# A change to a kernel

A Trainium2 kernel in Tile for eight cores. Each change is traced through the code before it is run; then its result is given, and at the end why.

## The inputs

From the reference program:

~~~python
D_MODEL = 1024
BATCH = 1
SEQ = 512
DEPTH = 2
CHUNK = 64
N_A_LAYERS = DEPTH // 2
N_B_LAYERS = DEPTH - N_A_LAYERS
MIX_WIDTH = D_MODEL
MEM_TOKENS = 256
MEM_HEADS = 4
MEM_WIDTH = D_MODEL // 4
MEM_HEAD_DIM = MEM_WIDTH // MEM_HEADS
A_WIDTH = MIX_WIDTH - MEM_WIDTH
A_HEADS = 4
A_HEAD_DIM = A_WIDTH // A_HEADS
A_CONV = 4
B_HEAD_DIM = 64
B_HEADS = A_WIDTH // B_HEAD_DIM
B_WIDTH = B_HEADS * B_HEAD_DIM
BAND_CHUNKS = 9
BAND = BAND_CHUNKS * CHUNK
KV_PAD = BAND - CHUNK
MAX_REL = 128
REL_SIZE = MAX_REL + CHUNK
D_FF = ((8 * D_MODEL // 3 + 127) // 128) * 128
FFN_CONV = 3
A_IN = 4 * A_WIDTH + 2 * A_HEADS + MEM_WIDTH
B_IN = B_WIDTH + MEM_WIDTH
EPS = 1e-6
kernel_name = "yoco_mlstm_chunkband_memxattn_convffn"
_drawn_inputs = setup_float32
def setup_float32(seed: int = 0) -> dict:
    key = jax.random.key(0)
    ks = jax.random.split(key, 24)
    f32 = jnp.float32
    def nrm(k, shape, scale):
        return jax.random.normal(k, shape, f32) * scale
    gate_b = jnp.concatenate([
        nrm(ks[5], (N_A_LAYERS, A_HEADS), 0.1),
        jnp.linspace(3.0, 6.0, A_HEADS, dtype=f32)[None, :] + nrm(ks[6], (N_A_LAYERS, A_HEADS), 0.1),
    ], axis=-1)
    return {
        "x": nrm(ks[0], (BATCH, SEQ, D_MODEL), 1.0),
        "mem": nrm(ks[1], (BATCH, MEM_TOKENS, D_MODEL), 1.0),
        "norm_mix_g": 1.0 + nrm(ks[2], (DEPTH, D_MODEL), 0.1),
        "norm_ffn_g": 1.0 + nrm(ks[3], (DEPTH, D_MODEL), 0.1),
        "a_w_in": nrm(ks[4], (N_A_LAYERS, D_MODEL, A_IN), D_MODEL ** -0.5),
        "a_gate_b": gate_b,
        "a_conv_w": nrm(ks[7], (N_A_LAYERS, A_CONV, 2 * A_WIDTH), A_CONV ** -0.5),
        "a_conv_b": nrm(ks[8], (N_A_LAYERS, 2 * A_WIDTH), 0.02),
        "a_head_g": 1.0 + nrm(ks[9], (N_A_LAYERS, A_WIDTH), 0.1),
        "a_w_out": nrm(ks[10], (N_A_LAYERS, MIX_WIDTH, D_MODEL), MIX_WIDTH ** -0.5),
        "kv_norm_g": 1.0 + nrm(ks[11], (D_MODEL,), 0.1),
        "w_kv": nrm(ks[12], (D_MODEL, 2 * B_WIDTH), D_MODEL ** -0.5),
        "b_w_in": nrm(ks[13], (N_B_LAYERS, D_MODEL, B_IN), D_MODEL ** -0.5),
        "b_rel_bias": nrm(ks[14], (N_B_LAYERS, B_HEADS, REL_SIZE), 0.5),
        "b_w_out": nrm(ks[15], (N_B_LAYERS, MIX_WIDTH, D_MODEL), MIX_WIDTH ** -0.5),
        "mem_w_kv": nrm(ks[16], (DEPTH, D_MODEL, 2 * MEM_WIDTH), D_MODEL ** -0.5),
        "ffn_w_up": nrm(ks[17], (DEPTH, D_MODEL, 2 * D_FF), D_MODEL ** -0.5),
        "ffn_conv_w": nrm(ks[18], (DEPTH, FFN_CONV, D_FF), FFN_CONV ** -0.5),
        "ffn_conv_b": nrm(ks[19], (DEPTH, D_FF), 0.02),
        "ffn_w_down": nrm(ks[20], (DEPTH, D_FF, D_MODEL), D_FF ** -0.5),
        "final_g": 1.0 + nrm(ks[21], (D_MODEL,), 0.1),
    }
def setup_float32(seed=0):
    import zlib
    import numpy as np
    out = dict(_drawn_inputs(seed))
    spreads = {}
    factors = {'a_conv_b': 7.497, 'kv_norm_g': 2.909, 'ffn_conv_b': 4.31}
    for name, (base, spread) in spreads.items():
        noise = np.random.default_rng([zlib.crc32(name.encode()), seed]).standard_normal(out[name].shape)
        drawn = base * np.exp(spread * noise) if base else spread * noise
        out[name] = __import__('jax').numpy.asarray(drawn.astype(out[name].dtype))
    for name, factor in factors.items():
        out[name] = (out[name] * factor).astype(out[name].dtype)
    return out
def setup_inputs():
    return {k: jnp.asarray(v).astype(jnp.bfloat16) for k, v in setup_float32(0).items()}
~~~

## The kernel

This version passes the check below.

~~~python
import math
import ml_dtypes
import numpy as np
import concourse.bass as bass
from concourse import mybir
BF = mybir.dt.bfloat16
F32 = mybir.dt.float32
ACT = mybir.ActivationFunctionType
ALU = mybir.AluOpType
AX = mybir.AxisListType
GROUPS = [list(range(8))]
ALL = ("core_a", "core_b", "hbm")
EPS = 1e-6
NEG = -1e30
FT = (128, 128, 96)
FO = (0, 128, 256)
def input_shard_spec():
    return {
        "b_rel_bias": (None, ("core_a", "core_b"), None),
        "ffn_conv_w": (None, None, ALL),
        "ffn_conv_b": (None, ALL),
        "a_head_g": (None, ALL),
    }
def _tables():
    t = np.zeros((128, 6, 128), np.float32)
    s = np.arange(128)
    t[:, 0] = np.eye(128)
    t[:, 1] = np.eye(128)[::-1]
    t[:, 2] = 1.0
    t[:96, 3, :96] = 1.0
    t[:, 4] = np.where(s[:, None] <= s[None, :], 0.0, NEG)
    t[:, 5] = np.where(s[:, None] <= s[None, :], 1.0, 0.0)
    f = np.stack([t[:, 0], t[:, 5]], 1)
    t = t[:, :5].astype(ml_dtypes.bfloat16)
    c = np.zeros((128, 5), np.float32)
    c[:96, 0] = 1.0
    c[96:, 1] = 1.0
    c[:, 2] = EPS
    c[:, 3] = 1.0
    c[:, 4] = math.log(EPS / 2)
    return t, f, c
def kernel(tc, ins, outs):
    nc = tc.nc
    out = outs[0]
    tab_np, tabf_np, col_np = _tables()
    tab_d = nc.inline_tensor(tab_np, name="tab_d")
    tabf_d = nc.inline_tensor(tabf_np, name="tabf_d")
    col_d = nc.inline_tensor(col_np, name="col_d")
    edram = nc.dram_tensor("edram", [2, 640], BF)
    def after(a, b):
        tc.add_manual_dep(a.ins, b.ins.name,
                          mybir.DependencyInfo(mybir.DependencyClass.Sync, mybir.DependencyReason.DATA),
                          reason="load pacing")
    with tc.sbuf_pool(name="sb", bufs=1) as sb, tc.sbuf_pool(name="wk", bufs=2) as wk, \
            tc.psum_pool(name="ps", bufs=7) as psp, \
            tc.psum_pool(name="pw", bufs=1) as pwp, \
            tc.manual_schedule(engines={mybir.EngineType.PE, mybir.EngineType.Activation, mybir.EngineType.DVE}), nc.allow_non_contiguous_dma(reason="weights"):
        early_cm = tc.sbuf_pool(name="early", bufs=1)
        where = [early_cm.__enter__()]
        def st(shape, dt, name, pool=None, **kw):
            return (pool or where[0]).tile(shape, dt, name=name, **kw)
        def bank(name, dt=F32):
            return psp.tile([128, 512 if dt == F32 else 1024], dt, name=name, tag="ps")
        def act(o, i, f, bias=0.0, scale=1.0, **kw):
            return nc.scalar.activation(o, i, f, bias=bias, scale=scale, **kw)
        def mm(o, l, r, start, stop):
            return nc.tensor.matmul(o, l, r, start=start, stop=stop, skip_group_check=True)
        pending = []
        def ld(o, i, gate=None, paced=False):
            d = nc.sync.dma_start(out=o, in_=i)
            if gate is not None:
                after(d, gate)
            if paced:
                if len(pending) >= 2:
                    after(d, pending[-2])
                pending.append(d)
            return d
        stt = nc.vector.scalar_tensor_tensor
        tt = nc.vector.tensor_tensor
        x_in = ins["x"][0]
        xt = [st([128, 1024], BF, f"xt{i}") for i in range(4)]
        consts = st([128, 5, 128], BF, "consts", sb)
        ident, anti, ones, onesE, tri = (consts[:, i] for i in range(5))
        for i in range(4):
            ld(xt[i][:], x_in[i * 128:(i + 1) * 128, :])
        grow = st([6, 1024], BF, "grow")
        nc.scalar.dma_start(out=consts[:, 0], in_=tab_d[:, 0])
        nc.scalar.dma_start(out=grow[0:2], in_=ins["norm_mix_g"][:])
        nc.scalar.dma_start(out=grow[2:4], in_=ins["norm_ffn_g"][:])
        nc.gpsimd.dma_start(grow[4:5], ins["kv_norm_g"][:].rearrange("(o n) -> o n", o=1))
        nc.gpsimd.dma_start(grow[5:6], ins["final_g"][:].rearrange("(o n) -> o n", o=1))
        cols = st([128, 5], F32, "cols", sb)
        nc.gpsimd.dma_start(cols[:], col_d[:])
        ft = st([128, 2, 128], F32, "ft")
        nc.gpsimd.dma_start(ft[:], tabf_d[:])
        identf, trif = ft[:, 0], ft[:, 1]
        nc.gpsimd.dma_start(consts[:, 1:5], tab_d[:, 1:5])
        epsc = st([128, 1], F32, "epsc", sb)[:]
        nc.vector.memset(epsc, EPS)
        zt = st([128, 512], BF, "zt", sb)
        nc.vector.memset(zt[:], 0.0)
        zr = st([128, 512], F32, "zr")
        nc.vector.memset(zr[:], 0.0)
        onesf = st([128, 128], F32, "onesf")
        nc.vector.memset(onesf[:], 1.0)
        onesr = st([1, 512], BF, "onesr")
        nc.vector.memset(onesr[:], 1.0)
        wps = pwp.tile([128, 512], F32, name="wps")
        def warm(n):
            for _ in range(n):
                mm(wps[:], zt[:, 0:128], zt[:], True, True)
        pid = nc.sync.partition_id()
        pr = pid // 2
        half = pid % 2
        aw = ins["a_w_in"][0].rearrange("(k p) n -> p k n", p=128)
        wm = st([128, 8, 64], BF, "wm")
        wgt = st([128, 8, 2], BF, "wgt")
        wq = st([128, 8, 256], BF, "wq")
        wk_ = st([128, 8, 256], BF, "wk_")
        wv = st([128, 8, 96], BF, "wv")
        wo = st([128, 8, 96], BF, "wo")
        crow = st([5, 2, 192], BF, "crow")
        brow = st([1, 2, 192], BF, "brow")
        gb = st([128, 2], BF, "gb")
        ld(wq[:], aw[:, :, bass.ds(pr * 192, 256)])
        for q in range(2):
            ld(crow[0:4, q], ins["a_conv_w"][0, :, bass.ds(q * 768 + pr * 192, 192)])
            ld(brow[:, q], ins["a_conv_b"][:, bass.ds(q * 768 + pr * 192, 192)])
        ld(wgt[:, :, 0:1], aw[:, :, bass.ds(3072 + pr, 1)])
        ld(wgt[:, :, 1:2], aw[:, :, bass.ds(3076 + pr, 1)])
        for q in range(2):
            ld(gb[:, q:q + 1], ins["a_gate_b"][0:1, bass.ds(q * 4 + pr, 1)].to_broadcast([128, 1]))
        ld(wk_[:], aw[:, :, bass.ds(768 + pr * 192, 256)])
        memt = st([128, 2, 1024], BF, "memt")
        ld(memt[:], ins["mem"][0].rearrange("(i p) n -> p i n", p=128))
        wmk = st([128, 8, 128], BF, "wmk")
        wmv = st([128, 8, 64], BF, "wmv")
        for l in range(2):
            mw = ins["mem_w_kv"][l].rearrange("(k p) n -> p k n", p=128)
            ld(wmk[:, :, l * 64:l * 64 + 64], mw[:, :, bass.ds(pr * 64, 64)])
            ld(wmv[:, :, l * 32:l * 32 + 32], mw[:, :, bass.ds(256 + pid * 32, 32)])
        ld(wm[:], aw[:, :, bass.ds(3080 + pr * 64, 64)])
        ld(wv[:], aw[:, :, bass.ds(1536 + pid * 96, 96)])
        ld(wo[:], aw[:, :, bass.ds(2304 + pid * 96, 96)])
        xo = st([64, 1024], BF, "xo")
        ld(xo[:], x_in[bass.ds(pid * 64, 64), :])
        hg = st([96, 1], BF, "hg")
        ld(hg[:], ins["a_head_g"][0].rearrange("(c o) -> c o", o=1))
        etab = st([1, 2, 192], BF, "etab")
        ext = st([1, 2, 640], BF, "ext")
        etf = st([1, 2, 192], F32, "etf")
        ld(etab[:, 0], ins["b_rel_bias"][0, bass.ds(half, 1), :])
        ld(etab[:, 1], ins["b_rel_bias"][0, 2:3, :])
        frow = st([8, 352], BF, "frow")
        ld(frow[0:6], ins["ffn_conv_w"][:].rearrange("l t c -> (l t) c"))
        ld(frow[6:8], ins["ffn_conv_b"][:])
        wup = [None, None]
        wdn = [None, None]
        def load_up(l, gate=None):
            wup[l] = st([128, 8, 704], BF, f"wup{l}", sb if l == 0 else None)
            uw = ins["ffn_w_up"][l].rearrange("(k p) n -> p k n", p=128)
            for a in range(2):
                ld(wup[l][:, a * 4:a * 4 + 4, 352:704], uw[:, a * 4:a * 4 + 4, bass.ds(2816 + pid * 352, 352)],
                   gate, True)
            for a in range(2):
                ld(wup[l][:, a * 4:a * 4 + 4, 0:352], uw[:, a * 4:a * 4 + 4, bass.ds(pid * 352, 352)], gate, True)
        def load_dn(l, j, gate=None):
            if j == 0:
                wdn[l] = [sb.tile([128, 8, 1024], BF, name=f"wdn{l}{q}", tag=f"wdn{q}") for q in range(3)]
            dw = ins["ffn_w_down"][l].rearrange("(r x) n -> x r n", x=352)
            for r0 in (0, 2, 4, 6):
                ld(wdn[l][j][:FT[j], r0:r0 + 2], dw[FO[j]:FO[j] + FT[j], r0:r0 + 2, :], gate, True)
        ts = nc.vector.tensor_scalar
        tset = st([128, 1], F32, "tset", sb)
        act(tset[:], epsc, ACT.Sqrt)
        warm(20)
        hT = st([128, 8, 512], BF, "hT")
        ssx = st([128, 4], F32, "ssx")
        rx = st([128, 4], F32, "rx")
        tp = [bank(f"tp{j}", BF) for j in range(4)]
        def xsum(i):
            junk = wk.tile([128, 1024], BF, name="junk")
            if i != 1:
                act(junk[:], xt[i][:], ACT.Square, scale=1.0 / 32, accum_out=ssx[:, i:i + 1])
            else:
                stt(junk[:], xt[i][:], 1.0 / 1024, xt[i][:], ALU.mult, ALU.mult, accum_out=ssx[:, i:i + 1])
        def xroot(i):
            act(rx[:, i:i + 1], ssx[:, i:i + 1], ACT.Sqrt, bias=epsc)
        def xtr(i):
            nc.vector.reciprocal(rx[:, i:i + 1], rx[:, i:i + 1])
            xs = wk.tile([128, 1024], BF, name="xs")
            nc.vector.tensor_scalar_mul(xs[:], xt[i][:], rx[:, i:i + 1])
            for k in range(8):
                c = (k % 2) * 512 + i * 128
                nc.tensor.transpose(tp[k // 2][:, c:c + 128], xs[:, k * 128:(k + 1) * 128], ident)
        xsum(0)
        xsum(1)
        xroot(0)
        xsum(2)
        xroot(1)
        xtr(0)
        warm(3)
        xsum(3)
        xroot(2)
        xtr(1)
        warm(3)
        gallf = st([128, 8, 6], F32, "gallf", sb)
        pt = bank("pt", BF)
        for k in range(8):
            nc.tensor.transpose(pt[:, k * 6:k * 6 + 6], grow[:, k * 128:(k + 1) * 128], ident[0:6, 0:6])
        nc.vector.tensor_copy(gallf[:], pt[:, 0:48].rearrange("p (k g) -> p k g", k=8))
        xtr(2)
        xroot(3)
        act(tset[:], epsc, ACT.Exp)
        warm(3)
        xtr(3)
        for k in range(8):
            src = tp[k // 2][:, (k % 2) * 512:(k % 2) * 512 + 512]
            if k in (1, 3, 5):
                act(hT[:, k], src, ACT.Identity, scale=gallf[:, k, 0:1])
            else:
                nc.vector.tensor_scalar_mul(hT[:, k], src, gallf[:, k, 0:1])
        def proj(w, c0, c1, name, src, ps=None, p0=0):
            n = c1 - c0
            ps = bank(name) if ps is None else ps
            for k in range(8):
                mm(ps[p0:p0 + n], w[:, k, c0:c1], src(k), k == 0, k == 7)
            return ps
        hsrc = lambda k: hT[:, k, :]
        qk = []
        xcs = []
        wqk2 = st([128, 8, 128], BF, "wqk2")
        nc.gpsimd.tensor_copy(wqk2[:, :, 0:64], wq[:, :, 128:192])
        nc.gpsimd.tensor_copy(wqk2[:, :, 64:128], wk_[:, :, 128:192])
        hgh = st([96, 1], F32, "hgh")
        nc.gpsimd.tensor_scalar_mul(hgh[:], hg[:], 0.5)
        def pq_block(b):
            ps = proj((wq, wk_, wqk2)[b], 0, 128, "pq", hsrc)
            xc = st([128, 512], BF, f"xc{b}")
            nc.scalar.copy(xc[:], ps[:])
            xcs.append(xc)
        def conv_block(b):
            xc = xcs[b]
            py = bank("py")
            for j, s in enumerate((0, 1, 2, 3)):
                mm(py[:, s:], dgw[:, b, 3 - s], xc[:, 0:512 - s], j == 0, False)
            if b < 2:
                mm(py[:], brow[:, b, 0:128], onesr[:], False, True)
            else:
                mm(py[0:64], brow[:, 0, 128:192], onesr[:], False, True)
                mm(py[64:128], brow[:, 1, 128:192], onesr[:], False, True)
            th = wk.tile([128, 512], BF, name="th")
            act(th[:], py[:], ACT.Tanh, scale=0.5)
            if b < 2:
                z = st([128, 512], BF, f"qk{b}")
                stt(z[:], th[:], 1.0, py[:], ALU.add, ALU.mult)
                qk.append(z)
            else:
                for h in range(2):
                    z = st([64, 512], BF, f"qk{b + h}")
                    sl = slice(h * 64, h * 64 + 64)
                    stt(z[:], th[sl], 1.0, py[sl], ALU.add, ALU.mult)
                    qk.append(z)
        pq_block(0)
        pg = bank("pg")
        for i in range(4):
            for k in range(8):
                mm(pg[:, i * 2:i * 2 + 2], hT[:, k, i * 128:(i + 1) * 128], wgt[:, k], k == 0, k == 7)
        gt = st([128, 8, 4], F32, "gt")
        gi, gf, e1, lf, pl, aa = (gt[:, i] for i in range(6))
        pgv = pg[:, 0:8].rearrange("p (i g) -> p g i", g=2)
        tt(gf, pgv[:, 1], gb[:, 1:2].to_broadcast([128, 4]), ALU.add)
        stt(e1, gf, -1.0, gf, ALU.mult, ALU.min)
        act(e1, e1, ACT.Exp)
        act(e1, e1, ACT.Ln, bias=cols[:, 3:4])
        tt(gi, pgv[:, 0], gb[:, 0:1].to_broadcast([128, 4]), ALU.add)
        cwf = st([128, 3, 4], F32, "cwf")
        pt = bank("pt", BF)
        for b, (q, c0, n, p0) in enumerate(((0, 0, 128, 0), (1, 0, 128, 0), (0, 128, 64, 0), (1, 128, 64, 64))):
            bb = min(b, 2)
            nc.tensor.transpose(pt[p0:p0 + n, bb * 4:bb * 4 + 4], crow[0:4, q, c0:c0 + n], ident[0:4, 0:4])
        nc.vector.tensor_copy(cwf[:], pt[:, 0:12].rearrange("p (b t) -> p b t", b=3))
        dgw = st([128, 3, 4, 128], BF, "dgw")
        def build_dg(b):
            for t_ in range(4):
                nc.vector.tensor_scalar_mul(dgw[:, b, t_], ident, cwf[:, b, t_:t_ + 1])
        build_dg(0)
        act(tset[:], epsc, ACT.Tanh)
        stt(lf, gf, 0.0, e1, ALU.min, ALU.subtract)
        nc.vector.memset(pl[:, 0:1], 0.0)
        for i in range(1, 4):
            tt(pl[:, i:i + 1], pl[:, i - 1:i], lf[:, i - 1:i], ALU.add)
        build_dg(1)
        pq_block(1)
        pF = bank("pF")
        nc.tensor.matmul(pF[:, 0:4], trif, lf, start=True, stop=False, skip_group_check=True)
        nc.tensor.matmul(pF[:, 0:4], onesf[:], pl, start=False, stop=True, skip_group_check=True)
        Fc = gt[:, 6]
        nc.vector.tensor_copy(Fc, pF[:, 0:4])
        tt(aa, gi, Fc, ALU.subtract)
        acol = gt[:, 7]
        nc.vector.tensor_scalar_add(acol, aa, math.log(0.25 / math.sqrt(192.0)))
        dga = st([128, 4, 128], F32, "dga")
        dgf = st([128, 4, 128], F32, "dgf")
        for dst, col in ((dga, aa), (dgf, Fc)):
            tt(dst[:], identf.unsqueeze(1).to_broadcast([128, 4, 128]), col.unsqueeze(2).to_broadcast([128, 4, 128]),
               ALU.mult)
        conv_block(0)
        pq_block(2)
        pa = bank("pa")
        pfb = bank("pfb")
        nc.tensor.matmul(pa[:], onesf[:], dga[:].rearrange("p i t -> p (i t)"), start=True, stop=True)
        build_dg(2)
        conv_block(1)
        nc.tensor.matmul(pfb[:], onesf[:], dgf[:].rearrange("p i t -> p (i t)"), start=True, stop=True)
        Mb = st([128, 512], F32, "Mb")
        nc.vector.tensor_tensor_scan(Mb[:], pa[:], zr[:], 0.0, ALU.max, ALU.max)
        nmd = st([128, 4, 128], F32, "nmd")
        tt(nmd[:], tri.unsqueeze(1).to_broadcast([128, 4, 128]), Mb[:].rearrange("p (i t) -> p i t", i=4),
           ALU.subtract)
        em = st([128, 512], F32, "em")
        Dm = [st([128, 512 - 128 * i], BF, f"Dm{i}") for i in range(4)]
        mT = st([128, 8, 256], BF, "mT")
        for i in range(2):
            pt = bank("pt", BF)
            for k in range(8):
                nc.tensor.transpose(pt[:, k * 128:(k + 1) * 128], memt[:, i, k * 128:(k + 1) * 128], ident)
            (nc.vector.tensor_copy if i else nc.scalar.copy)(
                mT[:, :, i * 128:(i + 1) * 128], pt[:].rearrange("p (k t) -> p k t", k=8))
        conv_block(2)
        tt(em[:], pfb[:], Mb[:], ALU.add)
        def dmask(i):
            act(Dm[i][:, 0:128], nmd[:, i], ACT.Exp, bias=acol[:, i:i + 1])
            if i < 3:
                act(Dm[i][:, 128:], Mb[:, 128 * (i + 1):512], ACT.Exp, bias=acol[:, i:i + 1], scale=-1.0)
        dmask(0)
        pk = bank("pk")
        for k in range(8):
            mm(pk[:, 0:256], wmk[:, k], mT[:, k], k == 0, k == 7)
        kmT = st([128, 256], BF, "kmT", sb)
        nc.vector.tensor_copy(kmT[:], pk[:, 0:256])
        pv = bank("pv")
        for i in range(2):
            for k in range(8):
                mm(pv[:, i * 64:i * 64 + 64], mT[:, k, i * 128:(i + 1) * 128], wmv[:, k], k == 0, k == 7)
        vm = st([128, 2, 64], BF, "vm", sb)
        nc.vector.tensor_copy(vm[:], pv[:, 0:128].rearrange("p (i d) -> p i d", i=2))
        ps = bank("pqm")
        proj(wm, 0, 64, "pqm", hsrc, ps)
        qm0 = st([64, 512], BF, "qm0")
        nc.scalar.mul(qm0[:], ps[0:64], 0.125)
        dmask(1)
        evac_turn = [0]
        class Unit:
            def __init__(self, i, nk, score, vsel, po, r0, r1):
                self.a = (i, nk, score, vsel, po, r0, r1)
            def front(self):
                i, nk, score, vsel, po, r0, r1 = self.a
                ps = bank("psc")
                score(ps)
                nmx = wk.tile([128, 1], F32, name="nmx", bufs=6)
                nc.vector.tensor_reduce(nmx[:], ps[:, 0:nk], op=ALU.max, axis=AX.X, negate=True)
                self.p = wk.tile([128, 512], BF, name="prob", bufs=5)
                sm = wk.tile([128, 1], F32, name="sm", bufs=6)
                act(self.p[:, 0:nk], ps[:, 0:nk], ACT.Exp, bias=nmx[:], accum_out=sm[:])
                rc = wk.tile([128, 1], F32, name="rc", bufs=6)
                nc.vector.reciprocal(rc[:], sm[:])
                self.dg = wk.tile([128, 128], BF, name="dg", bufs=5)
                nc.vector.tensor_scalar_mul(self.dg[:], ident, rc[:])
            def back(self):
                i, nk, score, vsel, po, r0, r1 = self.a
                pt = bank("ptp")
                for b in range(nk // 128):
                    mm(pt[:, b * 128:(b + 1) * 128], self.p[:, b * 128:(b + 1) * 128], self.dg[:], True, True)
                self.pT = wk.tile([128, 512], BF, name="pT", bufs=4)
                evac_turn[0] = (evac_turn[0] + 1) % 3
                (nc.scalar.copy if evac_turn[0] else nc.vector.tensor_copy)(self.pT[:, 0:nk], pt[:, 0:nk])
            def pv(self):
                i, nk, score, vsel, po, r0, r1 = self.a
                nb = nk // 128
                for b in range(nb):
                    mm(po[r0:r1, i * 128:(i + 1) * 128], vsel(b), self.pT[:, b * 128:(b + 1) * 128],
                       b == 0, b == nb - 1)
        def mem_units(q, kk, l, po):
            return [Unit(i, 256, (lambda ps, i=i: mm(ps[:, 0:256], q[:, i * 128:(i + 1) * 128], kk, True, True)),
                         (lambda b: vm[:, b, l * 32:l * 32 + 32]), po, 96, 128) for i in range(4)]
        mix = st([128, 2, 512], BF, "mix", sb)
        pmo = bank("pmo")
        mu = mem_units(qm0, kmT[0:64], 0, pmo)
        pnum = bank("pnum")
        pden = bank("pden")
        sds = []
        def s_block(i):
            n = 512 - 128 * i
            sl = slice(i * 128, (i + 1) * 128)
            ps = bank("pS")
            mm(ps[:, 0:n], qk[1][:, sl], qk[0][:, i * 128:], True, False)
            mm(ps[:, 0:n], qk[3][:, sl], qk[2][:, i * 128:], False, True)
            sd = wk.tile([128, 512], BF, name="sd", bufs=4)
            tt(sd[:, 0:n], ps[:, 0:n], Dm[i][:], ALU.mult)
            sds.append(sd)
        def n_block(i):
            n = 512 - 128 * i
            mm(pden[:, i * 128:], ones, sds[i][:, 0:n], i == 0, i == 3)
            mm(pnum[0:96, i * 128:], vt[:, i], sds[i][:, 0:n], i == 0, i == 3)
        vt = st([128, 4, 96], BF, "vt")
        og = st([96, 512], BF, "og")
        ogg = st([96, 512], BF, "ogg")
        dmx = st([128, 512], F32, "dmx")
        sqn = st([96, 512], BF, "sqn")
        def vproj():
            pvt = bank("pvt")
            for i in range(4):
                for k in range(8):
                    mm(pvt[:, i * 96:i * 96 + 96], hT[:, k, i * 128:(i + 1) * 128], wv[:, k], k == 0, k == 7)
            nc.scalar.copy(vt[:], pvt[:, 0:384].rearrange("p (i d) -> p i d", i=4))
        def oproj():
            po_ = proj(wo, 0, 96, "po", hsrc)
            act(og[:], po_[0:96], ACT.Tanh, scale=0.5)
            ts(ogg[:], og[:], 1.0, hgh[:], ALU.add, ALU.mult)
        def head_out(a):
            c = slice(a * 256, a * 256 + 256)
            act(sqn[:, c], pnum[0:96, c], ACT.Square)
            act(dmx[:, c], pden[:, c], ACT.Square, scale=math.sqrt(EPS / 2))
            stt(dmx[:, c], dmx[:, c], 1e-36, em[:, c], ALU.max, ALU.max)
            tt(mix[0:96, 0, c], pnum[0:96, c], ogg[:, c], ALU.mult)
        def head_v(a, pss):
            c = slice(a * 256, a * 256 + 256)
            mm(pss[:, c], onesE[0:96], sqn[:, c], True, True)
            stt(mix[:, 1, c], pss[:, c], 1.0 / 192, dmx[:, c], ALU.mult, ALU.add)
        mu[0].front()
        s_block(0)
        mu[1].front()
        dmask(2)
        dmask(3)
        act(em[:], em[:], ACT.Exp, bias=cols[:, 4:5], scale=-2.0)
        s_block(1)
        vproj()
        mu[0].back()
        mu[2].front()
        s_block(2)
        oproj()
        n_block(0)
        mu[1].back()
        mu[3].front()
        s_block(3)
        mu[0].pv()
        n_block(1)
        mu[2].back()
        mu[1].pv()
        n_block(2)
        n_block(3)
        mu[3].back()
        head_out(0)
        pss = bank("pss")
        mu[2].pv()
        head_v(0, pss)
        mu[3].pv()
        head_out(1)
        act(tset[:], epsc, ACT.Sqrt)
        head_v(1, pss)
        nc.scalar.copy(mix[96:128, 0], pmo[96:128])
        xT = st([128, 8, 64], F32, "xT", sb)
        pt = bank("pt", BF)
        for k in range(8):
            nc.tensor.transpose(pt[:, k * 64:(k + 1) * 64], xo[:, k * 128:(k + 1) * 128], ident[0:64, 0:64])
        fpar = st([128, 3, 8], F32, "fpar", sb)
        ptf = bank("ptf", BF)
        for j in range(3):
            nc.tensor.transpose(ptf[0:FT[j], j * 8:j * 8 + 8], frow[:, FO[j]:FO[j] + FT[j]], ident[0:8, 0:8])
        nc.vector.tensor_copy(xT[:], pt[:, 0:512].rearrange("p (k t) -> p k t", k=8))
        for j in range(3):
            nc.vector.tensor_copy(fpar[0:FT[j], j], ptf[0:FT[j], j * 8:j * 8 + 8])
        warm(10)
        nc.vector.memset(ext[:], 0.0)
        nc.vector.tensor_copy(etf[:], etab[:])
        for h in range(2):
            nc.vector.tensor_scalar_add(ext[:, h, 0:383], ext[:, h, 0:383], etf[:, h, 191:192])
            nc.vector.tensor_copy(ext[:, h, 383:575], etab[:, h, ::-1])
            nc.vector.tensor_scalar_add(ext[:, h, 575:640], ext[:, h, 575:640], etf[:, h, 0:1])
        wout0 = st([128, 8, 1024], BF, "wout0", sb, tag="wout")
        ow = ins["a_w_out"][0]
        for r0 in (0, 4):
            ld(wout0[0:96, r0:r0 + 4], ow[r0 * 96:r0 * 96 + 384, :].rearrange("(r p) n -> p r n", p=96), None, True)
        ld(wout0[96:128], ow[768:1024, :].rearrange("(r p) n -> p r n", p=32), None, True)
        load_up(0)
        load_dn(0, 0)
        load_dn(0, 1)
        load_dn(0, 2)
        early_cm.__exit__(None, None, None)
        late_cm = tc.sbuf_pool(name="late", bufs=1, reuse_waits="tile")
        where[0] = late_cm.__enter__()
        mixr = st([128, 8, 2, 64], BF, "mixr", sb)
        with tc.collective(replica_groups=GROUPS, shared_outs=[mixr[:]], sems=1) as cc:
            (s,) = cc.sems
            n = cc.remote_dma_broadcast_einops(mixr[:], mix[:], remote_sem=s, rearrange="R p a (S t) -> S p R a t")
            cc.wait_inc(s, n, acquire=[mixr[:]])
        v2 = st([128, 4, 64], F32, "v2")
        mv = mixr[:].rearrange("p (q h) a t -> p q h a t", h=2)
        tt(v2[:], mv[:, :, 0, 1], mv[:, :, 1, 1], ALU.add)
        rm = st([128, 4, 64], F32, "rm")
        mixn = st([128, 4, 2, 64], BF, "mixn")
        for p in range(2):
            act(rm[:, 2 * p:2 * p + 2], v2[:, 2 * p:2 * p + 2], ACT.Sqrt, bias=cols[:, 1:2], scale=cols[:, 0:1])
        for p in range(2):
            nc.vector.reciprocal(rm[:, 2 * p:2 * p + 2], rm[:, 2 * p:2 * p + 2])
            for h in range(2):
                tt(mixn[:, 2 * p:2 * p + 2, h], mv[:, 2 * p:2 * p + 2, h, 0], rm[:, 2 * p:2 * p + 2], ALU.mult)
        mixf = mixn[:].rearrange("p q h t -> p (q h) t")
        def norm(xin, gi_, name, wm_=8):
            ps = bank("pn")
            xg = []
            for a in range(2):
                sq = wk.tile([128, 4, 64], BF, name="sqx")
                act(sq[:], xin[a], ACT.Square, scale=1.0 / 32)
                for k in range(4):
                    mm(ps[:, 0:64], ones, sq[:, k], a == 0 and k == 0, a == 1 and k == 3)
                if gi_ is None:
                    xg.append(xin[a])
                else:
                    t = wk.tile([128, 4, 64], F32, name="xg")
                    tt(t[:], xin[a], gallf[:, a * 4:a * 4 + 4, gi_:gi_ + 1].to_broadcast([128, 4, 64]), ALU.mult)
                    xg.append(t[:])
            warm(wm_)
            r = wk.tile([128, 64], F32, name="rn")
            act(r[:], ps[:, 0:64], ACT.Sqrt, bias=epsc)
            act(tset[:], epsc, ACT.Tanh)
            nc.vector.reciprocal(r[:], r[:])
            res = []
            for a in range(2):
                h = st([128, 4, 64], BF, f"{name}{a}")
                tt(h[:], xg[a], r[:].unsqueeze(1).to_broadcast([128, 4, 64]), ALU.mult)
                res.append(h)
            return res
        def allgather(h, name):
            res = [st([128, 4, 512], BF, f"{name}{a}", tag=f"ag{a}", bufs=2) for a in range(2)]
            with tc.collective(replica_groups=GROUPS, shared_outs=[g[:] for g in res], sems=2) as cc:
                incs = [cc.remote_dma_broadcast_einops(res[a][:], h[a][:], remote_sem=cc.sems[a],
                                                       repeat="R p k t -> S p k (R t)") for a in range(2)]
                for a in range(2):
                    cc.wait_inc(cc.sems[a], incs[a], acquire=[res[a][:]])
            return lambda k: res[k // 4][:, k % 4, :]
        def addres(ps, xin, name):
            o = st([128, 4, 64], F32, name)
            tt(o[:], ps[:, 0:256].rearrange("p (k t) -> p k t", k=4), xin, ALU.add)
            return o[:]
        def outproj(w, m, xin, name):
            pd = [bank("pout") for _ in range(2)]
            for a, rs in ((0, range(4)), (1, range(4)), (0, range(4, 8)), (1, range(4, 8))):
                for r in rs:
                    for c in range(4):
                        mm(pd[a][:, c * 64:c * 64 + 64], w[:, r, (a * 4 + c) * 128:(a * 4 + c + 1) * 128], m(r),
                           r == 0 and c == 0, r == 7)
            return [addres(pd[a], xin[a], f"{name}{a}") for a in range(2)]
        def ffn(l, xin, gi_, name, in_window, after_send):
            h = norm(xin, gi_, f"h{name}")
            src = allgather(h, f"ag{name}")
            w = wup[l]
            pgs = [None] * 3
            pus = [None] * 3
            gate = []
            def up(dst, j, off, ks):
                if dst[j] is None:
                    dst[j] = bank("pup")
                for k in ks:
                    m_ = mm(dst[j][0:FT[j]], w[:, k, off + FO[j]:off + FO[j] + FT[j]], src(k), k == 0, k == 7)
                return m_
            lo, hi = range(4), range(4, 8)
            up(pgs, 0, 352, lo)
            up(pus, 0, 0, lo)
            g_ = up(pgs, 0, 352, hi)
            in_window(g_)
            up(pus, 0, 0, hi)
            up(pgs, 1, 352, range(8))
            up(pgs, 2, 352, range(8))
            up(pus, 1, 0, range(8))
            up(pus, 2, 0, range(8))
            ar_ = [st([FT[j], 8, 64], BF, f"ar{name}{j}") for j in range(3)]
            with tc.collective(replica_groups=GROUPS, shared_outs=[g[:] for g in ar_], sems=3) as cc:
                incs = []
                ys, zs = [], []
                def conv(j):
                    n = FT[j]
                    y = wk.tile([128, 512], F32, name="y")
                    act(y[:n], pgs[j][:n], ACT.Identity, bias=fpar[:n, j, 6 + l:7 + l],
                        scale=fpar[:n, j, l * 3 + 2:l * 3 + 3])
                    for s in (1, 2):
                        stt(y[:n, s:], pgs[j][:n, 0:512 - s], fpar[:n, j, l * 3 + 2 - s:l * 3 + 3 - s], y[:n, s:],
                            ALU.mult, ALU.add)
                    ys.append(y)
                def silu(j):
                    n = FT[j]
                    th = wk.tile([128, 512], BF, name="th")
                    act(th[:n], ys[j][:n], ACT.Tanh, scale=0.5)
                    z = wk.tile([128, 512], BF, name="z", bufs=3)
                    stt(z[:n], th[:n], 1.0, ys[j][:n], ALU.add, ALU.mult)
                    zs.append(z)
                def send(j):
                    n = FT[j]
                    a_ = st([n, 512], BF, f"a{name}{j}")
                    stt(a_[:], pus[j][:n], 0.5, zs[j][:n], ALU.mult, ALU.mult)
                    incs.append(cc.remote_dma_broadcast_einops(ar_[j][:], a_[:], remote_sem=cc.sems[j],
                                                               rearrange="R p (S t) -> S p R t"))
                conv(0)
                silu(0)
                send(0)
                conv(1)
                silu(1)
                conv(2)
                send(1)
                silu(2)
                act(tset[:], epsc, ACT.Sqrt)
                send(2)
                after_send()
                for j in range(3):
                    cc.wait_inc(cc.sems[j], incs[j], acquire=[ar_[j][:]])
            pd = [bank("pd") for _ in range(2)]
            seen = [False, False]
            def down(a, j):
                for r in range(8):
                    for c in range(4):
                        mm(pd[a][:, c * 64:c * 64 + 64],
                           wdn[l][j][:FT[j], r, (a * 4 + c) * 128:(a * 4 + c + 1) * 128], ar_[j][:, r],
                           not seen[a], j == 2 and r == 7)
                        seen[a] = True
            down(0, 0)
            down(1, 0)
            down(0, 1)
            down(1, 1)
            down(0, 2)
            x0 = addres(pd[0], xin[0], f"x{name}0")
            down(1, 2)
            x1_ = addres(pd[1], xin[1], f"x{name}1")
            return [x0, x1_]
        xTh = [xT[:, a * 4:a * 4 + 4] for a in range(2)]
        x1 = outproj(wout0, lambda r: mixf[:, r], xTh, "x1")
        w1q = st([128, 8, 128], BF, "w1q")
        w1k = st([128, 8, 128], BF, "w1k")
        w1v = st([128, 8, 96], BF, "w1v")
        w1m = st([128, 8, 64], BF, "w1m")
        bias = [st([128, 512], BF, f"bias{h}") for h in range(2)]
        wout1_ = [None]
        def window0(gate):
            ld(edram[:].rearrange("(o h) e -> o h e", o=1), ext[:])
            ed = edram[:]
            for h in range(2):
                ld(bias[h][:], bass.AP(tensor=ed.tensor, offset=h * 640, ap=[[1, 128], [1, 512]]))
                nc.gpsimd.memset(bias[h][64:128, 448:512], NEG)
            bw = ins["b_w_in"][0].rearrange("(k p) n -> p k n", p=128)
            kw = ins["w_kv"].rearrange("(k p) n -> p k n", p=128)
            own = pr * 192 + half * 64
            ld(w1m[:], bw[:, :, bass.ds(768 + pr * 64, 64)], gate, True)
            ld(w1q[:, :, 0:64], bw[:, :, bass.ds(own, 64)], gate, True)
            ld(w1q[:, :, 64:128], bw[:, :, bass.ds(pr * 192 + 128, 64)], gate, True)
            ld(w1k[:, :, 0:64], kw[:, :, bass.ds(own, 64)], gate, True)
            ld(w1k[:, :, 64:128], kw[:, :, bass.ds(pr * 192 + 128, 64)], gate, True)
            ld(w1v[:, :, 0:64], kw[:, :, bass.ds(own + 768, 64)], gate, True)
            ld(w1v[:, :, 64:96], kw[:, :, bass.ds(pr * 192 + half * 32 + 896, 32)], gate, True)
            wout1 = wout1_[0] = st([128, 8, 1024], BF, "wout1", sb, tag="wout")
            ow = ins["b_w_out"][0]
            ov = ow[0:768, :].rearrange("(q x) n -> x q n", x=192)
            w1o = wout1[:].rearrange("p (q h) n -> p q h n", h=2)
            for h in range(2):
                ld(w1o[0:64, :, h], ov[h * 64:h * 64 + 64], gate, True)
                ld(w1o[64:96, :, h], ov[128 + h * 32:160 + h * 32], gate, True)
            ld(wout1[96:128], ow[768:1024, :].rearrange("(r p) n -> p r n", p=32), gate, True)
            load_up(1, gate)
        def fold1():
            for k in range(8):
                nc.vector.tensor_scalar_mul(w1m[:, k], w1m[:, k], gallf[:, k, 1:2])
                nc.vector.tensor_scalar_mul(w1q[:, k], w1q[:, k], gallf[:, k, 1:2])
            for k in range(8):
                nc.vector.tensor_scalar_mul(w1k[:, k], w1k[:, k], gallf[:, k, 4:5])
                nc.vector.tensor_scalar_mul(w1v[:, k], w1v[:, k], gallf[:, k, 4:5])
        x2 = ffn(0, x1, 2, "f0", window0, fold1)
        y1 = norm(x2, None, "y1")
        src = allgather(y1, "agy")
        pq = bank("pq1")
        pk = bank("pk1")
        pqm = bank("pqm")
        for ks in (range(4), range(4, 8)):
            for k in ks:
                mm(pqm[64:128], w1m[:, k], src(k), k == 0, k == 7)
            for k in ks:
                gate1 = mm(pq[:], w1q[:, k], src(k), k == 0, k == 7)
            for k in ks:
                mm(pk[:], w1k[:, k], src(k), k == 0, k == 7)
        qm1 = st([128, 512], BF, "qm1")
        nc.scalar.mul(qm1[64:128], pqm[64:128], 0.125)
        load_dn(1, 0, gate1)
        load_dn(1, 1, gate1)
        load_dn(1, 2, gate1)
        po1 = bank("po1")
        mu = mem_units(qm1[64:128], kmT[64:128], 1, po1)
        mu[0].front()
        mu[1].front()
        qT = [st([64, 512], BF, f"qT{h}") for h in range(2)]
        kT = [st([64, 512], BF, f"kT{h}") for h in range(2)]
        nc.scalar.mul(qT[0][:], pq[0:64], 0.125)
        nc.vector.tensor_scalar_mul(qT[1][:], pq[64:128], 0.125)
        nc.scalar.copy(kT[0][:], pk[0:64])
        nc.vector.tensor_copy(kT[1][:], pk[64:128])
        pvt = bank("pvt")
        for i in range(4):
            for k in range(8):
                mm(pvt[:, i * 96:i * 96 + 96], src(k)[:, i * 128:(i + 1) * 128], w1v[:, k], k == 0, k == 7)
        v1 = st([128, 4, 96], BF, "v1")
        nc.scalar.copy(v1[:], pvt[:, 0:384].rearrange("p (i d) -> p i d", i=4))
        def band(h, i):
            nk = 128 * (i + 1)
            def score(ps):
                mm(ps[:, 0:nk], qT[h][:, i * 128:(i + 1) * 128], kT[h][:, 0:nk], True, False)
                mm(ps[:, 0:nk], anti, bias[h][:, 512 - nk:512], False, True)
            c0, c1 = (0, 64) if h == 0 else (64, 96)
            return Unit(i, nk, score, (lambda b: v1[:, b, c0:c1]), po1, c0, c1)
        units = mu + [band(h, i) for i in (3, 2, 1, 0) for h in range(2)]
        nf, nb, npv = 2, 0, 0
        while npv < len(units):
            if nf < len(units):
                units[nf].front()
                nf += 1
            if nb < len(units) and nb < nf - 3 or nf == len(units) and nb < nf:
                units[nb].back()
                nb += 1
            if npv < nb - 1 or nb == len(units):
                units[npv].pv()
                npv += 1
        mix1 = st([128, 512], BF, "mix1")
        nc.vector.tensor_copy(mix1[:, 256:512], po1[:, 256:512])
        nc.scalar.copy(mix1[:, 0:256], po1[:, 0:256])
        act(tset[:], epsc, ACT.Sqrt)
        warm(8)
        mixr1 = st([128, 8, 64], BF, "mixr1")
        with tc.collective(replica_groups=GROUPS, shared_outs=[mixr1[:]], sems=1) as cc:
            (s,) = cc.sems
            n = cc.remote_dma_broadcast_einops(mixr1[:], mix1[:], remote_sem=s, rearrange="R p (S t) -> S p R t")
            cc.wait_inc(s, n, acquire=[mixr1[:]])
        x3 = outproj(wout1_[0], lambda r: mixr1[:, r], x2, "x3")
        def window1(gate):
            pass
        x4 = ffn(1, x3, 3, "f1", window1, lambda: None)
        hf = norm(x4, 5, "hf", 0)
        pt = bank("pt", BF)
        for k in range(8):
            nc.tensor.transpose(pt[0:64, k * 128:(k + 1) * 128], hf[k // 4][:, k % 4], ident)
        fin = st([64, 1024], BF, "fin")
        nc.vector.tensor_copy(fin[:], pt[0:64])
        allo = st([64, 8, 1024], BF, "allo", sb, tag="wdn0")
        with tc.collective(replica_groups=GROUPS, shared_outs=[allo[:]], sems=1) as cc:
            (s,) = cc.sems
            n = cc.remote_dma_broadcast_einops(allo[:], fin[:], remote_sem=s, repeat="R p n -> S p R n")
            cc.wait_inc(s, n, acquire=[allo[:]])
        nc.sync.dma_start(out=out[0].rearrange("(r p) n -> p r n", p=64), in_=allo[:])
        late_cm.__exit__(None, None, None)
~~~

## The check

Each version is built for the chip and then run in the instruction-level simulator with its race detector on. The run must end, and the outputs must be finite and agree with the reference within bounds. A version can fail by a data race, a semaphore race, a deadlock, NaN or inf, wrong values, a read of memory that it has not written, or a refusal by the build. The simulator fills memory that was never written with NaN and refuses most reads of bytes that still belong to an earlier tile. Tile gives a tile its slot at its first write; tiles of one tag take their slots in the order in which the code first writes them, while other ready work may be reordered; a deadlock over slots is found when the kernel is built.

## Change 1, to the kernel above

~~~diff
--- before.py
+++ after.py
@@ -147,7 +147,7 @@
         hg = st([96, 1], BF, "hg")
         ld(hg[:], ins["a_head_g"][0].rearrange("(c o) -> c o", o=1))
         etab = st([1, 2, 192], BF, "etab")
-        ext = st([1, 2, 640], BF, "ext")
+        ext = st([1, 2, 640], BF, "ext", sb)
         etf = st([1, 2, 192], F32, "etf")
         ld(etab[:, 0], ins["b_rel_bias"][0, bass.ds(half, 1), :])
         ld(etab[:, 1], ins["b_rel_bias"][0, 2:3, :])
@@ -173,7 +173,7 @@
         ts = nc.vector.tensor_scalar
         tset = st([128, 1], F32, "tset", sb)
         act(tset[:], epsc, ACT.Sqrt)
-        warm(20)
+        warm(12)
         hT = st([128, 8, 512], BF, "hT")
         ssx = st([128, 4], F32, "ssx")
         rx = st([128, 4], F32, "rx")
@@ -198,21 +198,21 @@
         xroot(0)
         xsum(2)
         xroot(1)
+        gallf = st([128, 8, 6], F32, "gallf", sb)
+        ptg = bank("pt", BF)
+        for k in range(8):
+            nc.tensor.transpose(ptg[:, k * 6:k * 6 + 6], grow[:, k * 128:(k + 1) * 128], ident[0:6, 0:6])
         xtr(0)
-        warm(3)
+        warm(2)
         xsum(3)
         xroot(2)
         xtr(1)
-        warm(3)
-        gallf = st([128, 8, 6], F32, "gallf", sb)
-        pt = bank("pt", BF)
-        for k in range(8):
-            nc.tensor.transpose(pt[:, k * 6:k * 6 + 6], grow[:, k * 128:(k + 1) * 128], ident[0:6, 0:6])
-        nc.vector.tensor_copy(gallf[:], pt[:, 0:48].rearrange("p (k g) -> p k g", k=8))
+        warm(1)
+        nc.vector.tensor_copy(gallf[:], ptg[:, 0:48].rearrange("p (k g) -> p k g", k=8))
         xtr(2)
         xroot(3)
         act(tset[:], epsc, ACT.Exp)
-        warm(3)
+        warm(1)
         xtr(3)
         for k in range(8):
             src = tp[k // 2][:, (k % 2) * 512:(k % 2) * 512 + 512]
@@ -229,6 +229,7 @@
         hsrc = lambda k: hT[:, k, :]
         qk = []
         xcs = []
+        pqs = []
         wqk2 = st([128, 8, 128], BF, "wqk2")
         nc.gpsimd.tensor_copy(wqk2[:, :, 0:64], wq[:, :, 128:192])
         nc.gpsimd.tensor_copy(wqk2[:, :, 64:128], wk_[:, :, 128:192])
@@ -236,9 +237,23 @@
         nc.gpsimd.tensor_scalar_mul(hgh[:], hg[:], 0.5)
         def pq_block(b):
             ps = proj((wq, wk_, wqk2)[b], 0, 128, "pq", hsrc)
+            pqs.append(ps)
+            if b == 1:
+                xcs.append(None)
+                return
             xc = st([128, 512], BF, f"xc{b}")
             nc.scalar.copy(xc[:], ps[:])
             xcs.append(xc)
+        def conv_dve(b):
+            y = st([128, 512], F32, "yc")
+            act(y[:], pqs[b][:], ACT.Identity, bias=cbf[:, b:b + 1], scale=cwf[:, b, 3:4])
+            for s_ in (1, 2, 3):
+                stt(y[:, s_:], pqs[b][:, 0:512 - s_], cwf[:, b, 3 - s_:4 - s_], y[:, s_:], ALU.mult, ALU.add)
+            th = wk.tile([128, 512], BF, name="th")
+            act(th[:], y[:], ACT.Tanh, scale=0.5)
+            z = st([128, 512], BF, f"qk{b}")
+            stt(z[:], th[:], 1.0, y[:], ALU.add, ALU.mult)
+            qk.append(z)
         def conv_block(b):
             xc = xcs[b]
             py = bank("py")
@@ -280,6 +295,10 @@
             bb = min(b, 2)
             nc.tensor.transpose(pt[p0:p0 + n, bb * 4:bb * 4 + 4], crow[0:4, q, c0:c0 + n], ident[0:4, 0:4])
         nc.vector.tensor_copy(cwf[:], pt[:, 0:12].rearrange("p (b t) -> p b t", b=3))
+        cbf = st([128, 2], F32, "cbf")
+        ptb = bank("ptb", BF)
+        nc.tensor.transpose(ptb[:, 0:1], brow[0:1, 1, 0:128], ident[0:1, 0:1])
+        nc.vector.tensor_copy(cbf[:, 1:2], ptb[:, 0:1])
         dgw = st([128, 3, 4, 128], BF, "dgw")
         def build_dg(b):
             for t_ in range(4):
@@ -290,8 +309,8 @@
         nc.vector.memset(pl[:, 0:1], 0.0)
         for i in range(1, 4):
             tt(pl[:, i:i + 1], pl[:, i - 1:i], lf[:, i - 1:i], ALU.add)
-        build_dg(1)
         pq_block(1)
+        conv_block(0)
         pF = bank("pF")
         nc.tensor.matmul(pF[:, 0:4], trif, lf, start=True, stop=False, skip_group_check=True)
         nc.tensor.matmul(pF[:, 0:4], onesf[:], pl, start=False, stop=True, skip_group_check=True)
@@ -305,13 +324,15 @@
         for dst, col in ((dga, aa), (dgf, Fc)):
             tt(dst[:], identf.unsqueeze(1).to_broadcast([128, 4, 128]), col.unsqueeze(2).to_broadcast([128, 4, 128]),
                ALU.mult)
-        conv_block(0)
         pq_block(2)
+        qm0 = st([64, 512], BF, "qm0")
+        pqm = proj(wm, 0, 64, "pqm", hsrc)
+        nc.scalar.mul(qm0[:], pqm[0:64], 0.125)
         pa = bank("pa")
         pfb = bank("pfb")
         nc.tensor.matmul(pa[:], onesf[:], dga[:].rearrange("p i t -> p (i t)"), start=True, stop=True)
         build_dg(2)
-        conv_block(1)
+        conv_dve(1)
         nc.tensor.matmul(pfb[:], onesf[:], dgf[:].rearrange("p i t -> p (i t)"), start=True, stop=True)
         Mb = st([128, 512], F32, "Mb")
         nc.vector.tensor_tensor_scan(Mb[:], pa[:], zr[:], 0.0, ALU.max, ALU.max)
@@ -334,6 +355,20 @@
             if i < 3:
                 act(Dm[i][:, 128:], Mb[:, 128 * (i + 1):512], ACT.Exp, bias=acol[:, i:i + 1], scale=-1.0)
         dmask(0)
+        vt = st([128, 4, 96], BF, "vt")
+        og = st([96, 512], BF, "og")
+        ogg = st([96, 512], BF, "ogg")
+        def vproj():
+            pvt = bank("pvt")
+            for i in range(4):
+                for k in range(8):
+                    mm(pvt[:, i * 96:i * 96 + 96], hT[:, k, i * 128:(i + 1) * 128], wv[:, k], k == 0, k == 7)
+            nc.scalar.copy(vt[:], pvt[:, 0:384].rearrange("p (i d) -> p i d", i=4))
+        def oproj():
+            po_ = proj(wo, 0, 96, "po", hsrc)
+            act(og[:], po_[0:96], ACT.Tanh, scale=0.5)
+            ts(ogg[:], og[:], 1.0, hgh[:], ALU.add, ALU.mult)
+        vproj()
         pk = bank("pk")
         for k in range(8):
             mm(pk[:, 0:256], wmk[:, k], mT[:, k], k == 0, k == 7)
@@ -345,10 +380,7 @@
                 mm(pv[:, i * 64:i * 64 + 64], mT[:, k, i * 128:(i + 1) * 128], wmv[:, k], k == 0, k == 7)
         vm = st([128, 2, 64], BF, "vm", sb)
         nc.vector.tensor_copy(vm[:], pv[:, 0:128].rearrange("p (i d) -> p i d", i=2))
-        ps = bank("pqm")
-        proj(wm, 0, 64, "pqm", hsrc, ps)
-        qm0 = st([64, 512], BF, "qm0")
-        nc.scalar.mul(qm0[:], ps[0:64], 0.125)
+        oproj()
         dmask(1)
         evac_turn = [0]
         class Unit:
@@ -403,21 +435,8 @@
             n = 512 - 128 * i
             mm(pden[:, i * 128:], ones, sds[i][:, 0:n], i == 0, i == 3)
             mm(pnum[0:96, i * 128:], vt[:, i], sds[i][:, 0:n], i == 0, i == 3)
-        vt = st([128, 4, 96], BF, "vt")
-        og = st([96, 512], BF, "og")
-        ogg = st([96, 512], BF, "ogg")
         dmx = st([128, 512], F32, "dmx")
         sqn = st([96, 512], BF, "sqn")
-        def vproj():
-            pvt = bank("pvt")
-            for i in range(4):
-                for k in range(8):
-                    mm(pvt[:, i * 96:i * 96 + 96], hT[:, k, i * 128:(i + 1) * 128], wv[:, k], k == 0, k == 7)
-            nc.scalar.copy(vt[:], pvt[:, 0:384].rearrange("p (i d) -> p i d", i=4))
-        def oproj():
-            po_ = proj(wo, 0, 96, "po", hsrc)
-            act(og[:], po_[0:96], ACT.Tanh, scale=0.5)
-            ts(ogg[:], og[:], 1.0, hgh[:], ALU.add, ALU.mult)
         def head_out(a):
             c = slice(a * 256, a * 256 + 256)
             act(sqn[:, c], pnum[0:96, c], ACT.Square)
@@ -435,11 +454,9 @@
         dmask(3)
         act(em[:], em[:], ACT.Exp, bias=cols[:, 4:5], scale=-2.0)
         s_block(1)
-        vproj()
         mu[0].back()
         mu[2].front()
         s_block(2)
-        oproj()
         n_block(0)
         mu[1].back()
         mu[3].front()
@@ -641,10 +658,10 @@
         bias = [st([128, 512], BF, f"bias{h}") for h in range(2)]
         wout1_ = [None]
         def window0(gate):
-            ld(edram[:].rearrange("(o h) e -> o h e", o=1), ext[:])
+            ld(edram[:].rearrange("(o h) e -> o h e", o=1), ext[:], gate)
             ed = edram[:]
             for h in range(2):
-                ld(bias[h][:], bass.AP(tensor=ed.tensor, offset=h * 640, ap=[[1, 128], [1, 512]]))
+                ld(bias[h][:], bass.AP(tensor=ed.tensor, offset=h * 640, ap=[[1, 128], [1, 512]]), gate)
                 nc.gpsimd.memset(bias[h][64:128, 448:512], NEG)
             bw = ins["b_w_in"][0].rearrange("(k p) n -> p k n", p=128)
             kw = ins["w_kv"].rearrange("(k p) n -> p k n", p=128)
~~~

### Trace

1. The hunks, in diff order.
 - `ext` moves from pool `early` to `sb` (2560 bytes per partition).
 - `warm(20)` becomes `warm(12)`, touching bank `wps` only.
 - The `grow` transposes move ahead of `xtr(0)` into `ptg` (tag `ps`), and the `gallf` copy stays after `xtr(1)`. Later `warm` counts shrink.
 - List `pqs` is new. `pq_block(1)` makes no `xc1`, and new `conv_dve` uses `yc`, `cwf` and `cbf`.
 - `cbf` and bank `ptb` are new, fed from `brow`.
 - `build_dg(1)` goes. `conv_block(0)` moves up, and `conv_dve(1)` replaces `conv_block(1)`.
 - The `qm0` projection, `vproj` and `oproj` move up with `vt`, `og` and `ogg`.
 - The `edram` and `bias` DMAs gain `gate`.

2. Does `ext` still hold its data when the gated DMA reads it? It is written by DVE from `etab`/`etf` before `early_cm.__exit__`. The DMA now starts after `g_`, a matmul in the late phase. In `early`, those bytes would stay occupied until that DMA, while late tiles feed the matmul that is the gate. In `sb` they are not reused, so no late tile waits on them. The move closes that cycle.

3. Does the gate itself form a cycle? `g_` needs `wup[0]`, the allgather and `hT`-side results; it needs neither `bias` nor `ext`. `bias` is first read in `band` scores, after `ffn(0)`. Sync loads queued behind this DMA in `window0` are gated on the same matmul or needed later. `wup0` and `wdn0*` loads are traced before `window0`. No edge returns to `g_`.

4. Space, in bytes per partition, each tile padded to 32.
 - `sb`: consts 1280, cols/epsc/tset 96, zt 1024, wup0 11264, three wdn 49152, gallf 192, kmT 512, vm 256, mix 2048, xT 2048, fpar 96, wout 16384, mixr 2048, ext 2560: 88960.
 - `wk`: junk 4096, xs 4096, th 2048, nmx/sm/rc 576, prob 5120, dg 1280, pT 4096, sd 4096, sqx 1024, xg 2048, rn 512, y 4096, z 3072: 36160.
 - `early`: 40992 through `frow` without `ext`, with `etab` 768 and `etf` 1536 included; then hT 8192, ssx/rx 64, wqk2 2048, hgh 32, xc0 and xc2 2048, yc 2048, qk 4096, gt 128, cwf 64, cbf 32, dgw 3072, dga/dgf 4096, Mb/nmd/em 6144, Dm 2560, mT 4096, vt 768, og/ogg 2048, qm0 1024, dmx 2048, sqn 1024: 86624.
 - The total is 211744. The Trainium skill's page on SBUF gives about 208 KiB usable, so about 1,100 remain. Before the change the sum was 210688. `late` is near 74 KB, well under `early`. It fits, narrowly.

5. Does `ptg` upset the bank slots? It is first written before any `tp`, so it takes one slot and `tp[0..3]` four: five of seven. Its reader is the `gallf` copy on DVE, after the `xtr(1)` scaling, which needs nothing from a later bank. `gallf` is read first by `hT` after `xtr(3)`. `grow` comes from DMAs that wait on no PE work. Closed.

6. Who writes each operand of `conv_dve(1)`? `pqs[1]` is the `pq1` bank, filled by `proj(wk_, 0, 128)`. `cwf[:, 1, 3:4]` comes from the 12-column copy, whose block b=1 is `crow[0:4, 1, 0:128]`. `cbf[:, 1:2]` comes from `ptb[:, 0:1]`; column 0 of `cbf` is never written, but `cbf[:, b:b + 1]` with b=1 reads column 1 only. `cbf` is bound before the call. No unwritten byte is read.

7. Is the `ptb` transpose sound? `brow[0:1, 1, 0:128]` is [1,128], the identity is [1,1], the output [128,1] bf16. The Trainium skill's page on PSUM says a 2-byte transpose writes slot pairs and pairs a last lone slot with zero. Slot 0 is at the bank start, so element 0 lands in its own place and only unread slot 1 becomes zero. The VectorE bf16 read of column 0 is element-aligned. Correct value.

8. Does `conv_dve` compute the same sum? For s=0, ACT writes `y = w[3]*x + b`. For s=1, DVE adds `pq[:, 0:511]*cwf[...,2]` into `y[:, 1:]`; s=3 uses 0:509, tap 0, into `y[:, 3:]`. `conv_block` uses `dgw[:, b, 3 - s]` on the same offsets, with `brow[:, b, 0:128]` as bias. Each `stt` has one PSUM input and one SBUF input, with `y` exactly in place. Precision rises to fp32. The tanh and `(th+1)*y` match the old form. Values agree.

9. List order: `qk.append` runs in `conv_block(0)`, `conv_dve(1)`, then `conv_block(2)` twice, so `qk[0..3]` keep their meaning. `xcs` is [xc0, None, xc2], and only 0 and 2 are indexed. `dgw[:, 1]` is unwritten and now unread.

10. Does the longer life of `pq1` starve the `ps` tag? First writes run: pq0, pg, pt, ptb, pq1, py0, pF, pq2, pqm, pa, pfb. By `pa`, the program-order readers of pq0, pg, pt, ptb, py0, pF, pq2 and pqm are already issued on ACT or DVE, leaving pq1 and the new banks. `pfb` is written after `conv_dve(1)`, which frees pq1 without needing pfb. Then two `pt` and py2 follow with pa freed by the scan, and pvt, pk, pv and po with pfb freed too by `em`, each earlier in the code than those demands. Below, `pmo`, `pnum` and `pden` now compete with fewer tiles because pvt and po left that stretch.

11. Engine-order cycles: `conv_block(0)` on PE needs `xc0` and `dgw[:, 0]`, both issued earlier. Its DVE `stt` precedes the `Fc` copy, and pF on PE follows py0, so each waits backwards. `dmask(0)` and the vt copy are in ACT order before anything that needs them.

12. Moved reads: `wm`, `wv`, `wo` and `hg` load without pacing on sync; `hgh` comes from gpsimd. `vt` and `ogg` are complete before `n_block(0)` and `head_out`. ACT and DVE reads of pq1 are chained through `y`, so they do not overlap in the bank.

13. Nothing found fails. The riskiest new access is the single-column `ptb` transpose and its read, closed by `nc.vector.tensor_copy(cbf[:, 1:2], ptb[:, 0:1])` reading only the written slot. The remaining doubt is the narrow margin of about 1,100 bytes. The forecast is a pass.

Verdict before the run: it passes the check (chance of passing: 82 in 100).

### Result

The version passed the check.

## Why change 1 passed

A near version deadlocked:

~~~text
concourse.bass_interp.DeadlockException: Deadlock detected!
Core 0, ins I-744, BassTilePoolBoundary (release boundary of pool early) from kernel.py::507 deadlocked waiting for instruction I-897, InstDMACopy from kernel.py::70 to complete in instruction I-744
Core 0, ins I-744, BassTilePoolBoundary (release boundary of pool early) from kernel.py::507 deadlocked waiting for instruction I-2088, BassTileRelease from test.py::544 to start in instruction I-744
Core 0, ins I-745, BassTilePoolBoundary (alloc boundary of pool late) from kernel.py::509 deadlocked waiting for instruction I-744, BassTilePoolBoundary (release boundary of pool early) from kernel.py::507 to start in instruction I-745
[cut]
~~~

From that version to this one:

~~~diff
--- before.py
+++ after.py
@@ -148,5 +148,5 @@
         ld(hg[:], ins["a_head_g"][0].rearrange("(c o) -> c o", o=1))
         etab = st([1, 2, 192], BF, "etab")
-        ext = st([1, 2, 640], BF, "ext")
+        ext = st([1, 2, 640], BF, "ext", sb)
         etf = st([1, 2, 192], F32, "etf")
         ld(etab[:, 0], ins["b_rel_bias"][0, bass.ds(half, 1), :])
~~~

The place that could most easily have broken is the pool boundary between `early` and `late`. The added `gate` makes the `edram` load `ld(edram[:].rearrange("(o h) e -> o h e", o=1), ext[:], gate)` wait for `g_`, a matmul of `ffn(0)`. That matmul comes after tiles placed in `late`, such as `v2`, `mixn` and the allgather buffers.

In the near version `ext` stands in `early`. The message shows the rule: the release boundary of `early` (I-744) waits for an `InstDMACopy` issued by `ld` (I-897) to complete, and the alloc boundary of `late` (I-745) waits for I-744. The message does not name the tile, but I-897 is numbered after the boundary, and the only load that the code issues after it from a tile of `early` is the gated read of `ext`. The gate needs `late`, `late` needs `early` released, and `early` needs the gated read finished, so nothing moves.

The only differing line, `ext = st([1, 2, 640], BF, "ext", sb)`, takes that read out of `early`. The `bias` loads carry the gate too, but their source is `edram` and their destination is already in `late`.

Before the change `ext` also stood in `early`; what protected it was that its load had no `gate` and could finish before any `late` tile was needed. The rule comes from the message and the code, not from a skill page.

The trace in hindsight. The forecast was right. Step 2 decided it: it names the late tiles that feed the gate and says the move "closes that cycle"; step 3 adds that `g_` reads neither `bias` nor `ext`.

Step 10's bank order stands: after pfb the code writes the two `pt` banks, then py2, then pvt, pk, pv and po.

Step 4's totals agree with the printed shapes at 32-byte padding, but its margin rests on an approximate usable size, since this build's exact limit is not printed; the result settles only that the build found space. The pass also settles the `ptb` operand for the build and simulator; on the chip it is not run.

To carry over. When a DMA gains a dependency on a later instruction, check which pool holds its source: if that pool must be released before the later instruction's tiles can be allocated, that is a cycle, and one cure, the one used here, is to let the source live in a pool that outlasts both.
